# A change to a kernel

A Trainium2 kernel in Tile. Each change is traced through the code before it is run; then its result is given, and at the end why.

## The reference

~~~python
import numpy as np
def setup_inputs():
    batch, m, k, n = 16, 512, 512, 512
    return {
        "a": np.random.randn(batch, k, m).astype(np.float32),
        "b": np.random.randn(batch, n, k).astype(np.float32),
    }
def reference(a: np.ndarray, b: np.ndarray) -> np.ndarray:
    return np.matmul(a.transpose(0, 2, 1), b.transpose(0, 2, 1)).astype(np.float32)
import numpy as _np_drawn
_drawn = setup_inputs
def setup_inputs():
    _np_drawn.random.seed(27415084)
    return _drawn()
~~~

## The kernel

This version passes the check below.

~~~python
from contextlib import ExitStack
import concourse.bass as bass
import concourse.tile as tile
from concourse import bass_utils, mybir
from concourse.masks import make_identity
from concourse._compat import with_exitstack
@with_exitstack
def kernel_body(
    ctx: ExitStack,
    tc: tile.TileContext,
    a: bass.AP,
    b: bass.AP,
    out: bass.AP,
):
    nc = tc.nc
    P = 128
    B, K, M = a.shape
    _, N, _ = b.shape
    KO = K // P
    KJ = KO // 2
    MO = M // P
    NO = N // P
    assert B % 2 == 0
    f32 = mybir.dt.float32
    cdt = mybir.dt.bfloat16
    a_v = a.rearrange("b (ki ko) m -> b ki ko m", ko=KO)
    b_v = b.rearrange("b (ni no) k -> b ni no k", no=NO)
    out_v = out.rearrange("b (mi mo) n -> b mi mo n", mo=MO)
    LOADS = 4
    OUTS = 7
    LAG = 5
    with tc.tile_critical():
        sb = lambda name, shape, dt: ctx.enter_context(nc.sbuf_tensor(name, shape, dt))
        ps = lambda name, shape, dt: ctx.enter_context(nc.psum_tensor(name, shape, dt))
        sem = tc.alloc_semaphore
        a_sb = [sb(f"a_sb{s}", [P, KO, M], f32) for s in range(LOADS)]
        b_sb = [sb(f"b_sb{s}", [P, NO, K], f32) for s in range(LOADS)]
        o_sb = [sb(f"o_sb{s}", [P, MO, N], f32) for s in range(OUTS)]
        a_bf = [sb(f"a_bf{s}", [P, KO, M], cdt) for s in range(2)]
        b_bf = [sb(f"b_bf{s}", [P, NO, K], cdt) for s in range(2)]
        bt_sb = [sb(f"bt_sb{s}", [P, KJ, N], f32) for s in range(2)]
        identity = sb("identity", [P, P], f32)
        bt_ps = [ps(f"bt_ps{s}", [P, KJ, NO, P], f32) for s in range(2)]
        o_ps = [ps(f"o_ps{s}", [P, N], f32) for s in range(MO)]
        a_in = [sem(f"a_in{s}") for s in range(LOADS)]
        b_in = [sem(f"b_in{s}") for s in range(LOADS)]
        o_out = [sem(f"o_out{s}") for s in range(OUTS)]
        turned = sem("turned")
        summed = sem("summed")
        id_go = sem("id_go")
        bc_go = sem("bc_go")
        bt_go = sem("bt_go")
        ac_go = sem("ac_go")
        ac2_go = sem("ac2_go")
        oa_go = sem("oa_go")
        od_go = sem("od_go")
        def transposes(pe, x, y):
            w = b_bf[x][:].bitcast(f32).rearrange("p no (pk j) -> p no j pk", j=KJ)
            for j in range(KJ):
                for no in range(NO):
                    last = pe.transpose(bt_ps[y][:, j, no, :], w[:, no, j, :], identity[:])
            last.then_inc(turned, 1)
        def take(pe, s):
            pe.wait_ge(s, 1).then_inc(s, -1)
        def matmuls(pe, x, y, waits):
            a_r = a_bf[x][:].rearrange("p rk (pm rm) -> p rk rm pm", rm=MO)
            bt_h = bt_sb[y][:].bitcast(cdt).rearrange("p j (n h) -> p j h n", h=2)
            for rm in range(MO):
                waits(rm)
                for rk in range(KO):
                    last = pe.matmul(
                        o_ps[rm][:],
                        a_r[:, rk, rm, :],
                        bt_h[:, rk // 2, rk % 2, :],
                        start=(rk == 0),
                        stop=(rk == KO - 1),
                    )
                last.then_inc(summed, 1)
        def run_sp(sp):
            for i in range(B + LAG):
                s, use = i % LOADS, i // LOADS
                if i < B:
                    if use:
                        sp.wait_ge(turned, i - LOADS + 1)
                    sp.dma_start(b_sb[s][:], b_v[i]).then_inc(b_in[s], 16)
                    if use:
                        sp.wait_ge(summed, MO * (i - LOADS) + 1)
                    sp.dma_start(a_sb[s][:], a_v[i]).then_inc(a_in[s], 16)
                j = i - LAG
                if j >= 0:
                    if j + 2 < B:
                        sp.wait_ge(summed, MO * (j + 2))
                    else:
                        sp.wait_ge(summed, MO * (B - 1))
                        for s in (oa_go, od_go):
                            sp.wait_ge(s, 2 * (j + 3 - B))
                    sp.dma_start(out_v[j], o_sb[j % OUTS][:]).then_inc(o_out[j % OUTS], 16)
            for s in range(OUTS):
                sp.wait_ge(o_out[s], 16 * len(range(s, B, OUTS)))
        def run_pool(pool):
            pool.memset(identity[:], 0.0).then_inc(id_go, 1)
            pool.wait_ge(id_go, 1)
            pool.affine_select(
                out=identity[:],
                in_=identity[:],
                compare_op=mybir.AluOpType.not_equal,
                fill=1.0,
                base=0,
                pattern=[[-1, P]],
                channel_multiplier=1,
            ).then_inc(id_go, 1)
        def run_dve(dve):
            def cast(i):
                dve.wait_ge(b_in[i % LOADS], 16 * (i // LOADS + 1))
                dve.tensor_copy(b_bf[i % 2][:], b_sb[i % LOADS][:]).then_inc(bc_go, 1)
            def turn(i):
                dve.wait_ge(turned, i + 1)
                dve.tensor_copy(
                    bt_sb[i % 2][:].rearrange("p j (ni no) -> p j ni no", no=NO),
                    bt_ps[i % 2][:].rearrange("p j no ni -> p j ni no"),
                ).then_inc(bt_go, 1)
            dve.sem_inc(od_go, 2)
            cast(0)
            cast(1)
            turn(0)
            for i in range(B):
                if i + 2 < B:
                    turn(i + 1)
                if i >= OUTS:
                    dve.wait_ge(o_out[i % OUTS], 16 * (i // OUTS))
                for rm in (0, 2):
                    dve.wait_ge(summed, MO * i + rm + 1)
                    dve.tensor_copy(o_sb[i % OUTS][:, rm, :], o_ps[rm][:]).then_inc(od_go, 1)
                    if rm == 0 and i + 2 < B:
                        cast(i + 2)
                if i + 2 == B:
                    turn(i + 1)
                    s = (i + 1) % LOADS
                    dve.wait_ge(a_in[s], 16 * ((i + 1) // LOADS + 1))
                    dve.tensor_copy(
                        a_bf[(i + 1) % 2][:, KO // 2:, :], a_sb[s][:, KO // 2:, :]
                    ).then_inc(ac2_go, 1)
        def run_act(act):
            def cast(i, part=slice(None)):
                act.wait_ge(a_in[i % LOADS], 16 * (i // LOADS + 1))
                act.copy(a_bf[i % 2][:, part, :], a_sb[i % LOADS][:, part, :]).then_inc(ac_go, 1)
            act.sem_inc(oa_go, 2)
            cast(0)
            for i in range(B):
                if i + 2 < B:
                    cast(i + 1)
                if i >= OUTS:
                    act.wait_ge(o_out[i % OUTS], 16 * (i // OUTS))
                for rm in (1, 3):
                    act.wait_ge(summed, MO * i + rm + 1)
                    act.copy(o_sb[i % OUTS][:, rm, :], o_ps[rm][:]).then_inc(oa_go, 1)
                if i + 2 == B:
                    cast(i + 1, slice(0, KO // 2))
        def run_pe(pe):
            def steady(rm):
                take(pe, (od_go, oa_go)[rm % 2])
            def last(rm):
                pe.wait_ge((od_go, oa_go)[rm % 2], 1 + rm // 2)
            def multiply(x, y, waits):
                take(pe, bt_go)
                take(pe, ac_go)
                matmuls(pe, x, y, waits)
            def turn(x):
                take(pe, bc_go)
                transposes(pe, x, x)
            pe.wait_ge(id_go, 2)
            turn(0)
            with pe.Fori(0, B // 2 - 1) as _i:
                turn(1)
                multiply(0, 0, steady)
                turn(0)
                multiply(1, 1, steady)
            multiply(0, 0, steady)
            turn(1)
            pe.wait_ge(ac2_go, 1)
            multiply(1, 1, last)
        run_sp(nc.sync)
        run_pool(nc.gpsimd)
        run_dve(nc.vector)
        run_act(nc.scalar)
        run_pe(nc.tensor)
_INS = ['a', 'b']
_OUTS = [((16, 512, 512), 'float32')]
def kernel(**inputs):
    import numpy as _np
    import concourse.bacc as _bacc
    import concourse.tile as _tile
    from concourse import mybir as _mybir
    from concourse.bass_utils import run_bass_kernel_spmd as _run
    nc = _bacc.Bacc("TRN2", target_bir_lowering=False, num_devices=1)
    arrays, args = {}, []
    for name in _INS:
        a = _np.ascontiguousarray(inputs[name])
        if a.dtype.kind in "iu":
            a = a.astype(_np.int64)
        arrays[f"in_{name}_dram"] = a
        args.append(nc.dram_tensor(f"in_{name}_dram", a.shape, _mybir.dt.from_np(a.dtype), kind="ExternalInput").ap())
    for i, (shape, dtype) in enumerate(_OUTS):
        dt = _mybir.dt.from_np(_np.dtype(dtype))
        args.append(nc.dram_tensor(f"out_{i}_dram", shape, dt, kind="ExternalOutput").ap())
    with _tile.TileContext(nc) as tc:
        kernel_body(tc, *args)
    r = _run(nc, [arrays], core_ids=[0])
    got = tuple(r.results[0][f"out_{i}_dram"] for i in range(len(_OUTS)))
    return got[0]
~~~

## The check

Each version is built for the chip and then run in the instruction-level simulator with its race detector on. The run must end, and the outputs must be finite and agree with the reference within bounds. A version can fail by a data race, a semaphore race, a deadlock, NaN or inf, wrong values, a read of memory that it has not written, or a refusal by the build. The simulator fills memory that was never written with NaN and refuses most reads of bytes that still belong to an earlier tile. Tile gives a tile its slot at its first write; tiles of one tag take their slots in the order in which the code first writes them, while other ready work may be reordered; a deadlock over slots is found when the kernel is built.

## Change 1, to the kernel above

~~~diff
--- before.py
+++ after.py
@@ -41,7 +41,7 @@
         bt_sb = [sb(f"bt_sb{s}", [P, KJ, N], f32) for s in range(2)]
         identity = sb("identity", [P, P], f32)
         bt_ps = [ps(f"bt_ps{s}", [P, KJ, NO, P], f32) for s in range(2)]
-        o_ps = [ps(f"o_ps{s}", [P, N], f32) for s in range(MO)]
+        o_ps = [ps(f"o_ps{s}", [P, MO // 2, N], f32) for s in range(2)]
         a_in = [sem(f"a_in{s}") for s in range(LOADS)]
         b_in = [sem(f"b_in{s}") for s in range(LOADS)]
         o_out = [sem(f"o_out{s}") for s in range(OUTS)]
@@ -52,49 +52,30 @@
         bt_go = sem("bt_go")
         ac_go = sem("ac_go")
         ac2_go = sem("ac2_go")
+        od_go = sem("od_go")
         oa_go = sem("oa_go")
-        od_go = sem("od_go")
-        def transposes(pe, x, y):
-            w = b_bf[x][:].bitcast(f32).rearrange("p no (pk j) -> p no j pk", j=KJ)
-            for j in range(KJ):
-                for no in range(NO):
-                    last = pe.transpose(bt_ps[y][:, j, no, :], w[:, no, j, :], identity[:])
-            last.then_inc(turned, 1)
-        def take(pe, s):
-            pe.wait_ge(s, 1).then_inc(s, -1)
-        def matmuls(pe, x, y, waits):
-            a_r = a_bf[x][:].rearrange("p rk (pm rm) -> p rk rm pm", rm=MO)
-            bt_h = bt_sb[y][:].bitcast(cdt).rearrange("p j (n h) -> p j h n", h=2)
-            for rm in range(MO):
-                waits(rm)
-                for rk in range(KO):
-                    last = pe.matmul(
-                        o_ps[rm][:],
-                        a_r[:, rk, rm, :],
-                        bt_h[:, rk // 2, rk % 2, :],
-                        start=(rk == 0),
-                        stop=(rk == KO - 1),
-                    )
-                last.then_inc(summed, 1)
         def run_sp(sp):
+            def load(i):
+                s, use = i % LOADS, i // LOADS
+                if use:
+                    sp.wait_ge(turned, i - LOADS + 1)
+                sp.dma_start(b_sb[s][:], b_v[i]).then_inc(b_in[s], 16)
+                if use:
+                    sp.wait_ge(summed, MO * (i - LOADS) + 1)
+                sp.dma_start(a_sb[s][:], a_v[i]).then_inc(a_in[s], 16)
+            def store(j):
+                if j + 2 < B:
+                    sp.wait_ge(summed, MO * (j + 1) + 3)
+                else:
+                    sp.wait_ge(summed, MO * (B - 1))
+                    sp.wait_ge(od_go, 1 if j + 2 == B else 3)
+                    sp.wait_ge(oa_go, 1 if j + 2 == B else 3)
+                sp.dma_start(out_v[j], o_sb[j % OUTS][:]).then_inc(o_out[j % OUTS], 16)
             for i in range(B + LAG):
-                s, use = i % LOADS, i // LOADS
                 if i < B:
-                    if use:
-                        sp.wait_ge(turned, i - LOADS + 1)
-                    sp.dma_start(b_sb[s][:], b_v[i]).then_inc(b_in[s], 16)
-                    if use:
-                        sp.wait_ge(summed, MO * (i - LOADS) + 1)
-                    sp.dma_start(a_sb[s][:], a_v[i]).then_inc(a_in[s], 16)
-                j = i - LAG
-                if j >= 0:
-                    if j + 2 < B:
-                        sp.wait_ge(summed, MO * (j + 2))
-                    else:
-                        sp.wait_ge(summed, MO * (B - 1))
-                        for s in (oa_go, od_go):
-                            sp.wait_ge(s, 2 * (j + 3 - B))
-                    sp.dma_start(out_v[j], o_sb[j % OUTS][:]).then_inc(o_out[j % OUTS], 16)
+                    load(i)
+                if i >= LAG:
+                    store(i - LAG)
             for s in range(OUTS):
                 sp.wait_ge(o_out[s], 16 * len(range(s, B, OUTS)))
         def run_pool(pool):
@@ -109,6 +90,22 @@
                 pattern=[[-1, P]],
                 channel_multiplier=1,
             ).then_inc(id_go, 1)
+        def cast_a(eng, i, part):
+            s = i % LOADS
+            eng.wait_ge(a_in[s], 16 * (i // LOADS + 1))
+            copy = eng.copy if eng is nc.scalar else eng.tensor_copy
+            return copy(a_bf[i % 2][:, part, :], a_sb[s][:, part, :])
+        def copy_out(eng, i, rm):
+            s = i % OUTS
+            q = rm if isinstance(rm, int) else rm.stop - 1
+            if s != i:
+                eng.wait_ge(o_out[s], 16 * (i // OUTS))
+            eng.wait_ge(summed, MO * i + q + 1)
+            copy = eng.copy if eng is nc.scalar else eng.tensor_copy
+            h = q // 2
+            p = rm - 2 * h if isinstance(rm, int) else slice(None)
+            go = oa_go if eng is nc.scalar else od_go
+            copy(o_sb[s][:, rm, :], o_ps[h][:, p, :]).then_inc(go, 1)
         def run_dve(dve):
             def cast(i):
                 dve.wait_ge(b_in[i % LOADS], 16 * (i // LOADS + 1))
@@ -119,66 +116,75 @@
                     bt_sb[i % 2][:].rearrange("p j (ni no) -> p j ni no", no=NO),
                     bt_ps[i % 2][:].rearrange("p j no ni -> p j ni no"),
                 ).then_inc(bt_go, 1)
-            dve.sem_inc(od_go, 2)
+            dve.sem_inc(od_go, 1)
             cast(0)
             cast(1)
             turn(0)
-            for i in range(B):
-                if i + 2 < B:
-                    turn(i + 1)
-                if i >= OUTS:
-                    dve.wait_ge(o_out[i % OUTS], 16 * (i // OUTS))
-                for rm in (0, 2):
-                    dve.wait_ge(summed, MO * i + rm + 1)
-                    dve.tensor_copy(o_sb[i % OUTS][:, rm, :], o_ps[rm][:]).then_inc(od_go, 1)
-                    if rm == 0 and i + 2 < B:
-                        cast(i + 2)
-                if i + 2 == B:
-                    turn(i + 1)
-                    s = (i + 1) % LOADS
-                    dve.wait_ge(a_in[s], 16 * ((i + 1) // LOADS + 1))
-                    dve.tensor_copy(
-                        a_bf[(i + 1) % 2][:, KO // 2:, :], a_sb[s][:, KO // 2:, :]
-                    ).then_inc(ac2_go, 1)
+            for i in range(B - 2):
+                turn(i + 1)
+                copy_out(dve, i, slice(0, 2))
+                cast(i + 2)
+            copy_out(dve, B - 2, slice(0, 2))
+            turn(B - 1)
+            cast_a(dve, B - 1, slice(KO // 2, KO)).then_inc(ac2_go, 1)
+            copy_out(dve, B - 1, 0)
+            copy_out(dve, B - 1, 2)
         def run_act(act):
-            def cast(i, part=slice(None)):
-                act.wait_ge(a_in[i % LOADS], 16 * (i // LOADS + 1))
-                act.copy(a_bf[i % 2][:, part, :], a_sb[i % LOADS][:, part, :]).then_inc(ac_go, 1)
-            act.sem_inc(oa_go, 2)
-            cast(0)
-            for i in range(B):
-                if i + 2 < B:
-                    cast(i + 1)
-                if i >= OUTS:
-                    act.wait_ge(o_out[i % OUTS], 16 * (i // OUTS))
-                for rm in (1, 3):
-                    act.wait_ge(summed, MO * i + rm + 1)
-                    act.copy(o_sb[i % OUTS][:, rm, :], o_ps[rm][:]).then_inc(oa_go, 1)
-                if i + 2 == B:
-                    cast(i + 1, slice(0, KO // 2))
+            act.sem_inc(oa_go, 1)
+            cast_a(act, 0, slice(None)).then_inc(ac_go, 1)
+            for i in range(B - 2):
+                cast_a(act, i + 1, slice(None)).then_inc(ac_go, 1)
+                copy_out(act, i, slice(2, 4))
+            cast_a(act, B - 1, slice(0, KO // 2)).then_inc(ac_go, 1)
+            copy_out(act, B - 2, slice(2, 4))
+            copy_out(act, B - 1, 1)
+            copy_out(act, B - 1, 3)
         def run_pe(pe):
-            def steady(rm):
-                take(pe, (od_go, oa_go)[rm % 2])
-            def last(rm):
-                pe.wait_ge((od_go, oa_go)[rm % 2], 1 + rm // 2)
-            def multiply(x, y, waits):
-                take(pe, bt_go)
-                take(pe, ac_go)
-                matmuls(pe, x, y, waits)
+            def take(s):
+                pe.wait_ge(s, 1).then_inc(s, -1)
             def turn(x):
-                take(pe, bc_go)
-                transposes(pe, x, x)
+                take(bc_go)
+                w = b_bf[x][:].bitcast(f32).rearrange("p no (pk j) -> p no j pk", j=KJ)
+                for j in range(KJ):
+                    for no in range(NO):
+                        last = pe.transpose(bt_ps[x][:, j, no, :], w[:, no, j, :], identity[:])
+                last.then_inc(turned, 1)
+            def half(x, h, wait):
+                a_r = a_bf[x][:].rearrange("p rk (pm rm) -> p rk rm pm", rm=MO)
+                bt_h = bt_sb[x][:].bitcast(cdt).rearrange("p j (n h) -> p j h n", h=2)
+                wait((od_go, oa_go)[h])
+                for q in range(2):
+                    for rk in range(KO):
+                        last = pe.matmul(
+                            o_ps[h][:, q, :],
+                            a_r[:, rk, 2 * h + q, :],
+                            bt_h[:, rk // 2, rk % 2, :],
+                            start=(rk == 0),
+                            stop=(rk == KO - 1),
+                        )
+                    last.then_inc(summed, 1)
+            def multiply(x):
+                take(bt_go)
+                take(ac_go)
+                half(x, 0, take)
+                half(x, 1, take)
             pe.wait_ge(id_go, 2)
             turn(0)
             with pe.Fori(0, B // 2 - 1) as _i:
                 turn(1)
-                multiply(0, 0, steady)
+                multiply(0)
                 turn(0)
-                multiply(1, 1, steady)
-            multiply(0, 0, steady)
+                multiply(1)
+            take(bt_go)
+            take(ac_go)
+            half(0, 0, take)
             turn(1)
+            half(0, 1, take)
             pe.wait_ge(ac2_go, 1)
-            multiply(1, 1, last)
+            take(bt_go)
+            take(ac_go)
+            half(1, 0, lambda s: pe.wait_ge(s, 1))
+            half(1, 1, lambda s: pe.wait_ge(s, 1))
         run_sp(nc.sync)
         run_pool(nc.gpsimd)
         run_dve(nc.vector)
~~~

### Trace

1. The diff, hunk by hunk.
 - `o_ps` becomes two tensors `[P, MO // 2, N]` in f32, 4 KiB per partition each, in place of four of 2 KiB.
 - The `od_go` declaration moves. `transposes`, `take` and `matmuls` leave and return inside `run_pe`.
 - `run_sp`: `load` and `store`; the usual store wait falls from `MO * (j + 2)` to `MO * (j + 1) + 3`, and the tail waits on `od_go`/`oa_go` become 1 and 3.
 - `cast_a` and `copy_out` are new helpers for VectorE and ScalarE.
 - `run_dve`: seed 1, one copy of rows 0:2 per batch, a new tail.
 - `run_act`: seed 1, one copy of rows 2:4 per batch, the partial cast earlier.
 - `run_pe`: `half` takes one credit per pair of outputs; `turn(1)` moves between the halves of batch 14.

2. PSUM. `bt_ps` is 2 × 512 f32 per tensor, so two tensors are 8 KiB. `o_ps` is another 8 KiB. The total is 16384 bytes, exactly the eight banks, as before. Does one matmul cross a bank? `o_ps[h][:, q, :]` is 512 f32, which is 2048 bytes, and every preceding size is a multiple of 2 KiB, so each `q` has its own bank. The `start` of `q=1` therefore clears bits only in its own bank, and the q=0 sums survive.

3. Operands. `copy_out` with `slice(0, 2)` gives `o_sb[s][:, 0:2, :]` and `o_ps[0][:, :, :]`, both [128, 2, 512]. With `slice(2, 4)`, `q = 3`, `h = 1`, giving the same shape. With integers: rm 0 gives h 0, p 0; rm 1 gives h 0, p 1; rm 2 gives h 1, p 0; rm 3 gives h 1, p 1, all [128, 512]. The Trainium skill says in its advanced details page that one instruction may read several PSUM banks. VectorE and ScalarE may both read PSUM and write SBUF. `eng is nc.scalar` compares the object passed by `run_act(nc.scalar)` with the same attribute, which selects `copy` and `oa_go`.

4. Credits of `o_ps[0]`. The seed makes `od_go` 1. Batch 0 takes it to 0, two groups raise `summed` to 2, VectorE waits for `MO*0 + 1 + 1 = 2`, copies both banks and raises `od_go` to 1. Batch 1 then takes. In the middle, batch 7 needs the copy of batch 6; its wait is `4*7+2 = 30`. Can a stale credit admit batch i early? The i+1 takes need i+1 increments: the seed and copies 0 to i-1. None is spare.

5. Credits of `o_ps[1]`. ScalarE waits for `4i+4` and returns one `oa_go`. The count is the same. While it reads those two banks, PE writes only `o_ps[0]` or a `bt_ps`. No bank is shared.

6. Last batch. Fifteen takes by batches 0 to 14 leave `od_go` at 1 only after copy 14; `half(1, 0, ...)` waits for that 1. Could ScalarE's copy of rm 1 in batch 15 satisfy `oa_go >= 1` for `half(1, 1, ...)` before copy 14 is done? `copy_out(act, B - 2, slice(2, 4))` precedes it on ScalarE, whose queue the Trainium skill calls strict FIFO, so copy 14 supplies the 1 first. The reads wait at `summed` 61 and 63 on VectorE and 62 and 64 on ScalarE. When VectorE reads rm 0, PE writes the q=1 bank; rm 2 and rm 3 likewise lie in separate banks.

7. Stores. For j=0 the wait is 7, which is batch 1's third group. It follows both takes of batch 1, hence both copies of batch 0. For j=13 the wait is 59, after both takes of batch 14. For j=14 it is `summed >= 60`, when no take remains, then both credits at 1: copy 14. For j=15 both must reach 3: 1 + 15 − 15 + 2 = 3. Each value is reached, and none early.

8. Reuse of `o_sb`. Seven slots: batch 7 waits for `o_out[0] >= 16`, batch 14 for 32, batch 15 for `o_out[1] >= 32`, from stores 1 and 8. `s != i` is true exactly from i=7. The waits remain on both copying engines.

9. Does ScalarE cast into a live `a_bf`? `cast_a(i+1)` follows `copy_out(i-1)`, which waited for `4(i-1)+4`, the end of batch i-1 in that slot. The early partial cast of 15 follows copy 13, with wait 56; batch 13 is finished. VectorE's other half follows the wait 58. The two write rows 0:2 and 2:4 of dimension 1, disjoint. Batch 15 waits for `ac2_go` and the sixteenth `ac_go`. An `ac_go` of 2 may stand briefly, but its increments come from one engine in order.

10. B side. `cast(i + 2)` overwrites `b_bf[i % 2]` after VectorE has waited for `turned >= i+1`. `turn(i+1)` overwrites `bt_sb` used by batch i-1; its wait for `turned >= i+2` implies multiply i-1 ended, since PE issues those transposes afterwards and its matmuls complete in order. In the tail, PE transposes 15 into `bt_ps[1]`; `bt_go` for batch 13 was taken already, so VectorE's read of it is over. Meanwhile batch 14 uses `bt_sb[0]`.

11. Tail progress. PE half 0 of batch 14 raises 58; VectorE copies it, then waits `turned` 16. PE reaches that after `bc_go` from cast 15, issued on VectorE after copy 13. ScalarE's copy 13 grants half 1. Then `bt_go`, `ac2_go` and `ac_go` follow. No cycle appears.

12. SP progress. At i=15, load 15 needs `turned` 12 and `summed` 45, then store 10 needs 47. Batch 11 uses inputs through b 12, loaded long before. Store 7−7=0 is issued at i=5, so batch 7's copies are not blocked. Input slots: `turned >= i-3` and `summed >= 4(i-4)+1` still imply the casts that read them ended.

13. No fault survives. The riskiest access is batch 15's write of `o_ps[1]` on a plain wait, closed by ScalarE's order of copy 14 before its later increments. The forecast is that the run ends with correct values, with slight residual doubt over the builder's treatment of the two-bank copies.

Verdict before the run: it passes the check (chance of passing: 91 in 100).

### Result

The version passed the check. It also gave the right result on a Trainium2 chip.

## Why change 1 passed

A near version failed with a data race:

~~~text
PsumBankConflict: PSUM bank conflict (core 0): Activation READ(o_ps1) and the earlier DVE READ(o_ps1) both use PSUM bank 7, partitions 0-31, and nothing orders them: the earlier instruction is DVE instruction #51 and engine Activation is only synchronized with DVE instructions through #48.
Prior Instruction I-274 : DVE TensorCopy wait:S[summed]>=64 out=[dt.float32@o_sb1_set+1792:[[2048, 128], [1, 256]]] in=[dt.float32@o_ps1_set+768:[[1024, 128], [1, 256]]]  update:S[od_go]++1
Current Instruction I-351 : ACT TensorCopy wait:S[summed]>=64 out=[dt.float32@o_sb1_set+1536:[[2048, 128], [1, 256]]] in=[dt.float32@o_ps1_set+512:[[1024, 128], [1, 256]]]  update:S[oa_go]++1
~~~

From that version to this one:

~~~diff
--- before.py
+++ after.py
@@ -69,5 +69,5 @@
                 else:
                     sp.wait_ge(summed, MO * (B - 1))
-                    sp.wait_ge(od_go, 1 if j + 2 == B else 4)
+                    sp.wait_ge(od_go, 1 if j + 2 == B else 3)
                     sp.wait_ge(oa_go, 1 if j + 2 == B else 3)
                 sp.dma_start(out_v[j], o_sb[j % OUTS][:]).then_inc(o_out[j % OUTS], 16)
@@ -96,5 +96,5 @@
             copy = eng.copy if eng is nc.scalar else eng.tensor_copy
             return copy(a_bf[i % 2][:, part, :], a_sb[s][:, part, :])
-        def copy_out(eng, i, rm, n=slice(None)):
+        def copy_out(eng, i, rm):
             s = i % OUTS
             q = rm if isinstance(rm, int) else rm.stop - 1
@@ -106,5 +106,5 @@
             p = rm - 2 * h if isinstance(rm, int) else slice(None)
             go = oa_go if eng is nc.scalar else od_go
-            copy(o_sb[s][:, rm, n], o_ps[h][:, p, n]).then_inc(go, 1)
+            copy(o_sb[s][:, rm, :], o_ps[h][:, p, :]).then_inc(go, 1)
         def run_dve(dve):
             def cast(i):
@@ -130,5 +130,4 @@
             copy_out(dve, B - 1, 0)
             copy_out(dve, B - 1, 2)
-            copy_out(dve, B - 1, 3, slice(N // 2, N))
         def run_act(act):
             act.sem_inc(oa_go, 1)
@@ -140,5 +139,5 @@
             copy_out(act, B - 2, slice(2, 4))
             copy_out(act, B - 1, 1)
-            copy_out(act, B - 1, 3, slice(0, N // 2))
+            copy_out(act, B - 1, 3)
         def run_pe(pe):
             def take(s):
~~~

The weakest place is batch 15, where the two engines empty the same `o_ps` tensor with no semaphore between them. In every earlier batch VectorE reads only `o_ps[0]` and ScalarE only `o_ps[1]`. In batch 15 VectorE runs `copy_out(dve, B - 1, 0)` and `copy_out(dve, B - 1, 2)`, and ScalarE rows 1 and 3. Each row is 512 f32, 2048 bytes, one whole bank, so no two engines meet in one bank. PE is kept off by the waits 61, 63, 62 and 64, each set when that bank's group ends.

The near version gave row 3 to both engines: `copy_out(dve, B - 1, 3, slice(N // 2, N))` and `copy_out(act, B - 1, 3, slice(0, N // 2))`. Both wait for `summed` >= 64 and start from offsets 768 and 512 of `o_ps1`, disjoint columns of bank 7. The message names I-274 and I-351 and reports that nothing orders them. Here `copy_out(act, B - 1, 3)` alone reads that bank.

The rule is in the message and in the Trainium skill's PSUM page: two engines may not access one bank and quadrant at once, two reads included. By that page the near version would collide on a chip too wherever the two reads overlap in time (not run).

The trace in hindsight. The forecast was right. Step 6 decided it: "rm 2 and rm 3 likewise lie in separate banks", with step 2 fixing one 2048-byte bank per row. Recounted: credits 1 + 15 − 15 + 2 = 3, store waits 7, 59 and 47, slot waits 32, PSUM 16384 bytes; all agree. Step 4 gives a wrong number if its 30 is meant for the copy that batch 7 needs: copy 6 waits for `4*6+2 = 26`, and 30 is the wait of batch 7's own copy. The credit count there does not rest on it. The result settles step 13's doubt about the two-bank copies: the build accepts them, the simulator run is correct, and so was the chip's result. No step rested on left-out lines.

To carry over. When a change splits PSUM evacuation between VectorE and ScalarE, map each unordered pair of reads to its bank and quadrant: disjoint columns of one bank still conflict, while separate banks do not.
